# A change to a kernel

A Trainium2 kernel in raw Bass. Each change is traced through the code before it is run; then its result is given, and at the end why.

## The inputs

From the reference program:

~~~python
D_MODEL = 1024
BATCH = 1
SEQ = 512
DEPTH = 2
N_MEM = 256
HEAD_DIM = 64
ROPE_DIM = HEAD_DIM // 4
ROPE_THETA = 500000.0
RMS_EPS = 1e-6
N_TOK_HEADS = 12
N_MEM_HEADS = 4
MIX_WIDTH = (N_TOK_HEADS + N_MEM_HEADS) * HEAD_DIM
MEM_Q = N_MEM_HEADS * HEAD_DIM
D_FF = ((8 * D_MODEL // 3 + 255) // 256) * 256
Q_BLOCK = 128
DSA_KV_RANK = 128
DSA_NOPE = HEAD_DIM - ROPE_DIM
IDX_HEADS = 8
IDX_DIM = 64
DSA_TOPK_MAX = 256
DSA_COLS = [N_TOK_HEADS * HEAD_DIM, DSA_KV_RANK, ROPE_DIM,
            IDX_HEADS * IDX_DIM, IDX_DIM, IDX_HEADS, MEM_Q]
NSA_GROUPS = 2
NSA_HPG = N_TOK_HEADS // NSA_GROUPS
CMP_LEN = 32
CMP_STRIDE = 16
CMP_HIDDEN = 128
SLC_LEN = 64
SLC_TOP_MAX = 16
WIN = 512
NSA_Q_BLOCK = 64
FORCE_SCORE = 1e9
NSA_KV = NSA_GROUPS * HEAD_DIM
NSA_COLS = [N_TOK_HEADS * HEAD_DIM, NSA_KV, NSA_KV, NSA_KV, NSA_KV, NSA_KV, NSA_KV,
            N_TOK_HEADS * 3, MEM_Q]
N_A = (DEPTH + 1) // 2
N_B = DEPTH // 2
N_MIXERS = 2
N_GLA_LAYERS = (DEPTH + 1) // 2
def setup_inputs(seed=0):
    out = dict(first_inputs(seed))
    for name, value in second_inputs(seed + 1).items():
        if name != "x":
            out[name + "_2"] = value
    return out
def setup_inputs(seed=0):
    import zlib
    import numpy as np
    out = dict(_drawn_inputs(seed))
    spreads = {}
    factors = {'mem_norm': 8.0,
     'dsa_ckv_norm': 4.453,
     'nsa_cmp_pos_k': 64.0,
     'gla_b_gate_up_2': 8.0,
     'swa_sinks_2': 8.0,
     'ffn_norm': 3.913,
     'nsa_cmp_pos_v': 5.606,
     'nsa_cmp_k_w1': 4.038,
     'nsa_cmp_k_w2': 3.84}
    for name, (base, spread) in spreads.items():
        noise = np.random.default_rng([zlib.crc32(name.encode()), seed]).standard_normal(out[name].shape)
        drawn = base * np.exp(spread * noise) if base else spread * noise
        out[name] = __import__('jax').numpy.asarray(drawn.astype(out[name].dtype))
    for name, factor in factors.items():
        out[name] = (out[name] * factor).astype(out[name].dtype)
    return out
~~~

## The kernel

This version passes the check below. Parts that the changes do not touch are left out, as marked.

~~~python
from contextlib import ExitStack
import numpy as np
import concourse.bass as bass
from concourse import mybir
F32 = mybir.dt.float32
F32R = mybir.dt.float32r
BF16 = mybir.dt.bfloat16
I32 = mybir.dt.int32
ALU = mybir.AluOpType
ACT = mybir.ActivationFunctionType
AX = mybir.AxisListType
P = 128
SEQ, D, N_MEM, DEPTH = 512, 1024, 256, 2
KT = D // P
TT = SEQ // P
HD, ROPE = 64, 16
TOK_HEADS, MEM_HEADS = 12, 4
RANK, IDX_HEADS, IDX_DIM, TOPK = 128, 8, 64, 128
# ... lines 19 to 23 left out
GLA_HEADS, GLA_CHUNK = 4, 64
N_CHUNK = SEQ // GLA_CHUNK
GATE_NORM = 16.0
SWA_PAIRS = 8
EPS = 1e-6
# ... lines 29 to 32 left out
AHEAD = RING - 1
GAINS = ["attn0", "attn1", "ffn0", "ffn1", "final", "mem0", "mem1", "mixpre0", "mixpre1", "mixpost0",
# ... lines 35 to 43 stand in the diff
    jobs = [("sum.attn0", 0), ("ckv", 1), ("kidx", 1), ("ckvsum", 0), ("qidx0", 1), ("ckvinv", 0), ("rope.kidx", 0),
            ("qidx1", 1), ("memsum", 0), ("rope.qidx0", 0), ("qidx2", 1), ("meminv", 0), ("rope.qidx1", 0), ("qidx3", 1), ("rope.qidx2", 0)]
    jobs += [("widx", 1), ("rope.qidx3", 0), ("dsa_k", 1), ("widxT", 0), ("dsa_v", 0), ("rope.dsa_k", 0)]
# ... lines 47 to 51 left out
    for l in range(DEPTH):
        if l == 1:
# ... lines 54 to 58 left out
            jobs += [("rope.q1.3", 0), ("vsw.a", 0), ("rope.q1.4", 0), ("vsw.b", 2), ("rope.q1.5", 0), ("gates", 1)]
            jobs += [("qmem1.0", 1), ("gatesT", 0), ("qmem1.1", 1)]
        jobs += [(f"cat{l}.{j}", 0) for j in range(KT)]
# ... lines 62 to 73 stand in the diff
    for l in range(DEPTH):
        if l == 1:
            jobs += [(f"sq{j}", 1) for j in range(KT)] + [("sv", 1)] + [(f"sk{g}", 1) for g in range(2)] + [("svT", 0)]
# ... lines 77 to 88 left out
JOB, CHUNK, SMALL = {}, {}, {}
_chunks = _small = 0
for _n, (_name, _c) in enumerate(JOBS):
    JOB[_name], CHUNK[_name], SMALL[_name] = _n, _chunks, _small
    _chunks += _c
# ... lines 94 to 112 stand in the diff
PER_PAIR = {n: 18 if n.startswith("nsa") else 8 for n, _ in UNITS}
STREAMS = [[("dsa", 6, 0), ("mem0", 1, 0), ("mem0", 1, 1)],
# ... lines 115 to 132 left out
        follow = passes[n + 1] if n + 1 < len(passes) else None
# ... lines 134 to 151 left out
def program(nc, A):
    with ExitStack() as ctx:
        def sb(name, shape, dt=F32, where=ctx):
            return where.enter_context(nc.sbuf_tensor(name, shape, dt))
        def sem(name):
            return ctx.enter_context(nc.semaphore(name))
# ... lines 158 to 166 left out
            k_dsa = [sb(f"k_dsa_{part}", [P, SEQ], F32R, s) for part in ("hi", "lo")]
# ... lines 168 to 172 left out
                ckv = sb("ckv", [P, SEQ], where=s2)
# ... lines 174 to 177 left out
                widx = sb("widx", [P, TT, IDX_HEADS], where=s2)
# ... lines 179 to 192 left out
            k_nsa = [sb(f"k_nsa_{part}", [P, 4, SEQ], F32R, s) for part in ("hi", "lo")]
# ... lines 194 to 215 left out
            rstd_nsa = sb("rstd_nsa", [P, SEQ], where=s)
# ... lines 217 to 223 stand in the diff
            decay = sb("decay", [P, 4, N_CHUNK], where=s)
            with ExitStack() as s2:
                glr = sb("glr", [P, SEQ], where=s2)
                w_gate = sb("w_gate", [16, 4 * P], where=s2)
                g_ab = sb("g_ab", [P, SEQ], where=s2)
                g_la = sb("g_la", [P, SEQ], where=s2)
                g_cum = sb("g_cum", [P, SEQ], where=s2)
                g_exp = sb("g_exp", [P, SEQ], where=s2)
# ... lines 232 to 240 stand in the diff
            sk = sb("sk", [P, 2, SEQ], where=s)
            sv = sb("sv", [P, TT, P], where=s)
            k_swa = [sb(f"k_swa_{part}", [P, 2, SEQ], F32R, s) for part in ("hi", "lo")]
# ... lines 244 to 257 left out
        h_hi = sb("h_hi", [P, KT, SEQ], F32R)
        h_lo = sb("h_lo", [P, KT, SEQ], F32R)
        tmp = sb("tmp", [P, 2, SEQ])
        sq = sb("sq", [P, 2, SEQ])
        sqacc = sb("sqacc", [P, SEQ])
        diag = sb("diag", [P, SEQ])
        spare = sb("spare", [P, SEQ])
# ... lines 265 to 274 left out
        ones = sb("ones", [P, P])
        eps = sb("eps", [P, 1])
# ... lines 277 to 285 left out
        rinv = sb("rinv", [P, 9])
        oscale = sb("oscale", [P, 9])
        mean_sq = sb("mean_sq", [P, TT])
        both_gains = sb("both_gains", [P, KT])
        eps_out = sb("eps_out", [P, TT])
        root, inv_root = rinv[:, 0:TT], oscale[:, 0:TT]
        def gains_at(name, k):
            return cols[:, bass.ds(GAINS.index(name) * KT + k, 1)]
        def norm_tile(k):
            return (tmp, sq)[k // 2 % 2][:, k % 2, :]
# ... lines 296 to 298 left out
        bank = [ctx.enter_context(nc.psum_tensor(f"bank{b}", [P, SEQ], F32)) for b in range(8)]
# ... lines 300 to 304 left out
        def index_bank(n):
# ... lines 306 to 311 stand in the diff
            return bank[2 + n % 6][:, 0:2 * P]
        consts_in, mem_in, x_in = sem("consts_in"), sem("mem_in"), [sem("x_in0"), sem("x_in1")]
        cmp_in, gla_in = sem("cmp_in"), sem("gla_in")
        raw_loaded = [sem(f"raw_loaded{b}") for b in range(RAW)]
        hi_ready, lo_ready = sem("hi_ready"), sem("lo_ready")
        chunks_used = sem("chunks_used")
        small_done = sem("small_done")
        evacuated = [sem(f"evacuated{b}") for b in range(2)]
        consts_made = sem("consts_made")
        sq_done, sq_added = sem("sq_done"), sem("sq_added")
        h_made, h_rounded = sem("h_made"), sem("h_rounded")
        h_ready = [sem("h_ready_even"), sem("h_ready_odd")]
        diag_ready, root_ready = sem("diag_ready"), sem("root_ready")
        late_sum, late_inverse, swa_biased = sem("late_sum"), sem("late_inverse"), sem("swa_biased")
# ... lines 326 to 328 left out
        gain_rounded, gain_split = sem("gain_rounded"), [sem("gain_split_even"), sem("gain_split_odd")]
        gained_sq_done, gained_sq_added = sem("gained_sq_done"), sem("gained_sq_added")
        x_normed, m_scaled = sem("x_normed"), sem("m_scaled")
# ... lines 332 to 344 left out
        cat_rounded = sem("cat_rounded")
# ... lines 346 to 355 stand in the diff
            return cols[:, n:n + 1]
        def wait_evacuated(eng, name, later=0):
            n = JOB[name]
            eng.wait_ge(evacuated[n % 2], n // 2 + 1 + later)
        def wait_product(eng, name, later=0):
            chunks = dict(JOBS)[name]
            if chunks:
                eng.wait_ge(chunks_used, CHUNK[name] + chunks + later)
            else:
                eng.wait_ge(small_done, SMALL[name] + 1)
        def of(name):
            return bank[JOB[name] % 2]
# ... lines 368 to 418 left out
        def _(pool):
# ... lines 420 to 520 left out
            for j in range(6):
                pool.wait_ge(q_rounded, 2 * j + 2)
                for hh, (part, hi, lo) in enumerate(both_heads("dsa", j, q0[:, j, :])):
                    if j or hh:
                        pool.wait_ge(q_split, 2 * j + hh)
                    else:
                        pool.wait_ge(idx_added, 3 * IDX_HEADS)
# ... lines 528 to 534 stand in the diff
                pool.wait_ge(q_split, heads)
                attention_stream(pool, passes, attention_begin, pair_of_heads)
# ... lines 537 to 540 left out
        def _(pe):
            def bank_free(n, per=0, i=0):
                if per or n >= 2:
                    pe.wait_ge(evacuated[n % 2], n // 2 + per // 2 * i)
            def chunk_ready(t, per=0, i=0):
                pe.wait_ge(lo_ready, t + 1 + per * i)
            def three(out, w, xs, first, last, swap=False):
                (wh, wl), (xh, xl) = w, xs
                for n, (a, b) in enumerate(((wh, xh), (wh, xl), (wl, xh))):
                    if swap:
                        a, b = b, a
                    r = nc.tensor.matmul(out, a, b, start=first and n == 0, stop=last and n == 2)
                return r
# ... lines 554 to 563 left out
            def slot(t, k, width=P):
                return (w_hi[:, t % RING, k * P:k * P + width], w_lo[:, t % RING, k * P:k * P + width])
            def column_tile(name, hs=(h_hi, h_lo), n=SEQ, last=True, norm=None, cat=None):
                t = CHUNK[name]
                bank_free(JOB[name])
                chunk_ready(t)
                for k in range(0 if norm else KT):
                    if cat == "gla":
                        pe.wait_ge(go_split, k + 1)
                    elif cat:
                        wait_evacuated(pe, f"{cat}.{k}")
                    r = three(of(name)[:, 0:n], slot(t, k), (hs[0][:, k, :], hs[1][:, k, :]), k == 0, last and k == KT - 1)
                if norm:
                    r = after_norm(of(name)[:, 0:n], t, hs, norm)
                if last:
                    r.then_inc(chunks_used, 1)
# ... lines 580 to 605 left out
            def normed(name, k):
                if name in GAINED:
                    pe.wait_ge(gain_split[k % 2], KT // 2 * GAINED.index(name) + k // 2 + 1)
                    return
                pe.wait_ge(h_ready[k % 2], KT // 2 * NORMS.index(name) + k // 2 + 1)
# ... lines 611 to 619 left out
            def inverse_roots(job, n=SEQ):
                job = inverse_of(job)
                bank_free(JOB[job])
                pe.wait_ge(diag_ready, INVERSES.index(job) + 1)
                nc.tensor.matmul(of(job)[:, 0:n], ones[:, :], diag[:, 0:n], start=True, stop=True).then_inc(small_done, 1)
# ... lines 625 to 640 stand in the diff
                for a in range(TT):
                    r = nc.tensor.matmul(late_sum_bank[:, a:a + 1], sqacc[:, a * P:(a + 1) * P], ones[:, 0:1], start=True, stop=True)
# ... lines 643 to 649 stand in the diff
                wait_evacuated(pe, name)
                nc.tensor.matmul(of(job)[:, :], perm[:, :], rope_tile(name)[0], start=True, stop=True).then_inc(small_done, 1)
# ... lines 652 to 659 left out
            def scores(kind, pair, u, i):
# ... lines 661 to 803 left out
            column_tile("ckv", norm="attn0")
# ... lines 805 to 817 left out
            column_tile("qidx3")
            rope("qidx2")
            column_tile("widx")
# ... lines 821 to 854 left out
            for l in range(DEPTH):
# ... lines 856 to 910 left out
                concat(f"cat{l}", f"mem{l}", UNIT0[f"mem{l}"] + 16)
                for j in range(KT):
# ... lines 913 to 931 stand in the diff
                name = f"gket{h}"
                bank_free(JOB[name])
# ... lines 934 to 983 left out
            for l in range(DEPTH):
                if l == 1:
                    for j in range(KT):
                        column_tile(f"sq{j}", norm=None if j else "mixpre1")
# ... lines 988 to 997 left out
                    pe.wait_ge(k_split, 7)
# ... lines 999 to 1005 stand in the diff
                    if half:
                        sum_squares(f"mlppre{l}")
# ... lines 1008 to 1010 left out
        def _(act):
            following = [0]
            def split(t, per=0, i=0):
# ... lines 1014 to 1017 left out
            def split_ahead(t):
                while following[0] <= min(t + AHEAD, N_CHUNKS - 1):
                    split(following[0])
                    following[0] += 1
            def product(name, c=None):
                n = dict(JOBS)[name]
                if n:
                    split_ahead(CHUNK[name] + n - 1)
                wait_product(act, name)
            def move(name, out, src=None, func=ACT.Copy, **how):
                product(name)
                nc.scalar.activation(out, of(name)[:, 0:SEQ] if src is None else src, func, **how).then_inc(evacuated[JOB[name] % 2], 1)
            def square(k, name, src, n=SEQ, ready=None, later=0):
                b = 9 * SUMS.index(name)
                if b or k >= 2:
# ... lines 1033 to 1042 stand in the diff
                    return
                product(job)
                nc.scalar.activation(root[:, 0:n // P], of(job)[:, 0:n // P], ACT.Sqrt, scale=scale, bias=eps[:, 0:1]).then_inc(evacuated[JOB[job] % 2], 1)
            def round_norm(name, hi, n=SEQ):
                for k in range(KT):
                    act.wait_ge(h_made, KT * NORMS.index(name) + k + 1)
                    nc.scalar.activation(hi[:, k, :], norm_tile(k)[:, 0:n], ACT.Copy).then_inc(h_rounded, 1)
# ... lines 1050 to 1153 left out
            def down(prefix, per_tile, step, name, src):
                t0, n0 = CHUNK[f"{prefix}.0"], JOB[f"{prefix}.0"]
                def body(i, ahead):
                    for j in range(step):
                        for c in range(per_tile):
                            ahead(j * per_tile + c)
# ... lines 1160 to 1168 stand in the diff
                            nc.scalar.activation(tmp[:, j % 2, :], tile, ACT.Square,
                                                 scale=cols[:, bass.ds(GAINS.index("final") * KT + j + step * i, 1)]).then_inc(gained_sq_done, 1)
# ... lines 1171 to 1223 left out
            for l in range(DEPTH):
# ... lines 1225 to 1285 left out
                for j in range(KT):
                    split_ahead(CHUNK[f"wo{l}.{j}"])
                    wait_evacuated(act, f"wo{l}.{j}")
                    nc.scalar.activation(h_hi[:, j, :], x[:, j, :], ACT.Identity, scale=col(f"ffn{l}", j)).then_inc(gain_rounded, 1)
                    square(j, f"ffn{l}", x[:, j, :])
# ... lines 1291 to 1327 stand in the diff
                elif stage == "outputs":
                    for j in range(2):
# ... lines 1330 to 1333 left out
                        nc.scalar.activation(g_o[j][:, h, :], of(name)[:, :], ACT.Copy).then_inc(act_step, 1)
                        nc.scalar.activation(sq[:, j, :], of(name)[:, :], ACT.Square).then_inc(evacuated[JOB[name] % 2], 1)
# ... lines 1336 to 1345 stand in the diff
                    root_late("mixpre1")
# ... lines 1347 to 1377 left out
        def _(dve):
            steps = [0]
            def step(ins):
                steps[0] += 1
                ins.then_inc(dve_step, 1)
                dve.wait_ge(dve_step, steps[0])
# ... lines 1384 to 1399 left out
            def on_diagonal(by_token, a=TT):
# ... lines 1401 to 1413 stand in the diff
            def inverse(job, n=SEQ):
# ... lines 1415 to 1417 left out
            def release(job):
                dve.sem_inc(evacuated[JOB[inverse_of(job)] % 2], 1)
            def norm(name, src, hi, lo, rstd, n=SEQ):
                b = NORMS.index(name)
# ... lines 1422 to 1428 stand in the diff
                        dve.wait_ge(h_ready[part], KT // 2 * b)
                whole(0)
                whole(1)
                for k in range(0, KT, 2):
                    if k + 2 < KT:
                        whole(k + 2)
                    dve.wait_ge(h_rounded, KT * b + k + 1)
                    nc.vector.tensor_tensor(lo[:, k, :], norm_tile(k)[:, 0:n], hi[:, k, :].bitcast(F32), ALU.subtract).then_inc(h_ready[0], 1)
                    if k + 2 < KT:
                        whole(k + 3)
                dve.wait_ge(h_made, KT * (b + 1))
# ... lines 1440 to 1575 left out
            def concat(prefix, n):
                hi, lo = concat_of(n)
# ... lines 1578 to 1581 left out
            def rest_late(name, k):
                dve.wait_ge(gain_rounded, KT * GAINED.index(name) + k + 1)
                nc.vector.scalar_tensor_tensor(h_lo[:, k, :], x[:, k, :], col(name, k), h_hi[:, k, :].bitcast(F32),
                                               ALU.mult, ALU.subtract).then_inc(gain_split[k % 2], 1)
            def inverse_late(name, out):
# ... lines 1587 to 1593 stand in the diff
                with dve.Fori(0, FT // 2) as i:
                    for f in range(2):
# ... lines 1596 to 1625 left out
            def down(prefix, per_tile, step_, name, dst, add):
# ... lines 1627 to 1630 left out
                with dve.Fori(0, KT // step_) as i:
                    for j in range(step_):
                        b = bank[(n0 + j) % 2][:, :]
                        d = dst[:, bass.ds(step_ * i + j, 1), :].rearrange("p a n -> p (a n)")
# ... lines 1635 to 1644 stand in the diff
                            dve.wait_ge(gained_sq_done, j + 1 + step_ * i)
                            dve.wait_ge(gained_sq_added, j + 2 + step_ * i)
                            nc.vector.tensor_tensor(spare[:, :], spare[:, :], tmp[:, j % 2, :], ALU.add).then_inc(gained_sq_added, 1)
# ... lines 1648 to 1665 left out
            nc.vector.scalar_tensor_tensor(ckv_n[:, :], ckv[:, :], col("ckv"), rstd, ALU.mult, ALU.mult).then_inc(ckv_normed, 1)
# ... lines 1667 to 1693 left out
            for l in range(DEPTH):
                if l == 1:
# ... lines 1696 to 1703 left out
                    for c, s_ in enumerate("kv"):
                        for g in range(2):
# ... lines 1706 to 1710 left out
                            for half in range(2):
# ... lines 1712 to 1716 left out
                                ins = nc.vector.tensor_tensor(out, win, pos, ALU.add)
# ... lines 1718 to 1733 left out
                for j in range(KT):
                    name = f"wo{l}.{j}"
                    wait_product(dve, name)
                    nc.vector.tensor_tensor(x[:, j, :], x[:, j, :], of(name)[:, :], ALU.add).then_inc(evacuated[JOB[name] % 2], 1)
                    rest_late(f"ffn{l}", j)
                    add_square(j, f"ffn{l}")
                inverse_late(f"ffn{l}", rstd_late)
# ... lines 1741 to 1767 stand in the diff
                dve.wait_ge(g_exped, 3 * h + 2)
                wait_evacuated(dve, f"gq{h}")
                nc.vector.tensor_copy(decay[:, h, :], g_exp[:, :].rearrange("p (n c) -> p n c", c=GLA_CHUNK)[:, :, GLA_CHUNK - 1])
                nc.vector.scalar_tensor_tensor(gq[:, h, :], gq[:, h, :], float(P) ** -0.5, g_exp[:, :], ALU.mult, ALU.mult).then_inc(g_gated, 1)
                nc.vector.tensor_tensor(k_inv[:, h, :], gk[:, h, :], g_inv[:, :], ALU.mult).then_inc(g_gated, 1)
# ... lines 1773 to 1778 stand in the diff
                name = f"gatt{h}"
                wait_product(dve, name)
                nc.vector.copy_predicated(attT[:, h % 2, :, :], gla_mask[:, :].unsqueeze(1).to_broadcast([P, TT, P]),
                                          of(name)[:, :].rearrange("p (a n) -> p a n", a=TT)).then_inc(evacuated[JOB[name] % 2], 1)
                for n in range(N_CHUNK - 1):
# ... lines 1784 to 1787 left out
                    if n:
                        dve.wait_ge(state_made, (N_CHUNK - 2) * h + n)
                        ins = nc.vector.scalar_tensor_tensor(state[:, h % 2, n + 1, :], state[:, h % 2, n, :], decay[:, h, n:n + 1], state_bank(n),
# ... lines 1791 to 1797 left out
            def gla_norm(h):
                wait_product(dve, f"goinv{h}")
                rstd = of(f"goinv{h}")
                for j in range(2):
# ... lines 1802 to 1816 stand in the diff
                elif stage == "norm":
# ... lines 1818 to 1909 left out
    q, ckv, k_rope, q_idx, k_idx, w_idx, q_mem = np.split(w, np.cumsum([768, 128, 16, 512, 64, 8]).tolist(), 1)
# ... lines 1911 to 1920 left out
        gate, upw = np.split(v["ffn_w_in"][l], 2, 1)
# ... lines 1922 to 1924 left out
    q, k, vv, g, glr = np.split(w, np.cumsum([512, 512, 1024, 1024]).tolist(), 1)
# ... lines 1926 to 1938 left out
    inv = 500000.0 ** (-np.arange(0, ROPE, 2, dtype=np.float64) / ROPE)
# ... lines 1940 to 1961 left out
        for name, src in (("attn", "attn_norm"), ("ffn", "ffn_norm"), ("mem", "mem_norm"), ("mixpre", "ln_mix_pre_2"),
                          ("mixpost", "ln_mix_post_2"), ("mlppre", "ln_mlp_pre_2"), ("mlppost", "ln_mlp_post_2")):
# ... lines 1964 to 1986 left out
def build(nc, arrays):
    A = {n[3:]: nc.dram_tensor(n, a.shape, mybir.dt.from_np(a.dtype), kind="ExternalInput").ap() for n, a in arrays.items()}
# ... lines 1989 to 1998 left out
~~~

## The check

Each version is built for the chip and then run in the instruction-level simulator with its race detector on. The run must end, and the outputs must be finite and agree with the reference within bounds. A version can fail by a data race, a semaphore race, a deadlock, NaN or inf, wrong values, a read of memory that it has not written, or a refusal by the build. The simulator fills memory that was never written with NaN and refuses most reads of bytes that still belong to an earlier tile.

## Change 1, to the kernel above

~~~diff
--- before.py
+++ after.py
@@ -35,9 +35,9 @@
          "mixpost1", "mlppre0", "mlppre1", "mlppost0", "mlppost1", "swa_b_out", "swa_b_q"]
 EXTRA = ["ckv", "gla_b0", "gla_b1", "gla_b2", "gla_b3", "gla_n0", "gla_n1", "swa_bk0", "swa_bk1", "swa_bv"]
 N_COLS = len(GAINS) * KT + len(EXTRA)
-GLA_STAGES = [("gate", 0), ("gate", 1), ("scores", 0), ("gate", 2), ("scores", 1), ("gate", 3), ("outputs", 0), ("gate", 4), ("scores", 2), ("sum", 0),
-              ("outputs", 1), ("gate", 5), ("norm", 0), ("scores", 3), ("sum", 1), ("outputs", 2), ("gate", 6), ("norm", 1), ("sum", 2),
-              ("outputs", 3), ("gate", 7), ("norm", 2), ("split", 0), ("sum", 3), ("split", 1), ("norm", 3), ("split", 2), ("split", 3)]
+GLA_STAGES = [("scores", 0), ("gate", 0), ("scores", 1), ("gate", 1), ("outputs", 0), ("gate", 2), ("scores", 2), ("sum", 0), ("outputs", 1),
+              ("gate", 3), ("norm", 0), ("scores", 3), ("sum", 1), ("outputs", 2), ("gate", 4), ("norm", 1), ("sum", 2), ("outputs", 3),
+              ("gate", 5), ("norm", 2), ("split", 0), ("sum", 3), ("gate", 6), ("split", 1), ("split", 2), ("gate", 7), ("norm", 3), ("split", 3)]
 def inverse_of(job):
     return job.replace("sum", "inv")
 def plan():
@@ -62,12 +62,9 @@
         jobs += [(f"wo{l}.{j}", 1) for j in range(KT)]
         jobs += [(f"up{l}.{j}", 1) for j in range(2 * FT)]
         jobs += [(f"down{l}.{j}", 3) for j in range(KT)]
-        if l == 1:
-            jobs += [("sum.final", 0)]
-    jobs += [("glr", 1), ("gk0", 1), ("inv.x", 0)]
-    jobs += [(f"gk{h}", 1) for h in range(1, 4)] + [(f"gq{h}", 1) for h in range(4)]
+    jobs += [("glr", 1)] + [(f"gk{h}", 1) for h in range(4)] + [(f"gq{h}", 1) for h in range(4)]
     for h in range(4):
-        jobs += [(f"gz{h}", 0), (f"gv{h}.a", 0), (f"gv{h}.b", 2)]
+        jobs += [(f"gv{h}.a", 0), (f"gv{h}.b", 2)]
     for stage, h in GLA_STAGES:
         jobs += {"gate": [(f"gg{h}", 1)], "scores": [(f"gket{h}", 0), (f"gatt{h}", 0), (f"gds{h}", 0)],
                  "outputs": [(f"go{h}.{j}", 0) for j in range(2)], "sum": [(f"gosum{h}", 0)], "norm": [(f"goinv{h}", 0)], "split": []}[stage]
@@ -94,19 +91,21 @@
     _small += _c == 0
 N_CHUNKS = _chunks
 INVERSES = [name for name, _ in JOBS if "inv" in name]
-for _late, _next in (("ffn0", "final"), ("attn1", "final"), ("ffn1", "final"), ("mixpre1", "mixpost1")):
-    INVERSES.insert(INVERSES.index(f"inv.{_next}"), f"inv.{_late}")
-GAINED = ["ffn0", "attn1", "ffn1", "mlppre0", "mixpre1", "mlppre1"]
+for _late in ("ffn0", "attn1", "ffn1", "mixpre0", "x"):
+    INVERSES.insert(INVERSES.index("goinv0"), f"inv.{_late}")
+INVERSES.insert(INVERSES.index("inv.mixpost1"), "inv.mixpre1")
+GAINED = ["ffn0", "attn1", "ffn1", "mixpre0", "mlppre0", "mixpre1", "mlppre1"]
 AFTER_ADD = ["mlppre0", "mixpre1", "mlppre1"]
 FOLLOWED = {"mixpost0": "mlppre0", "mlppost0": "mixpre1", "mixpost1": "mlppre1"}
-ROOTED = ["ffn0", "attn1", "ffn1", "final", "mlppost0", "mixpre1", "mlppost1"]
-LATE = ["ffn0", "attn1", "ffn1", "mixpre1"]
-FIRST = {"attn0": "ckv", "mem0": "qidx3", "mem1": "widx", "mixpre0": "glr",
+ROOTED = ["ffn0", "attn1", "ffn1", "mixpre0", "mlppost0", "mixpre1", "mlppost1"]
+LATE = ["ffn0", "attn1", "ffn1", "mixpre0", "mixpre1"]
+SPREAD = ["ffn0", "attn1", "ffn1", "mixpre0", "x", "mixpre1"]
+FIRST = {"attn0": "ckv", "mem0": "qidx3", "mem1": "widx",
          "mlppre0": "mup00.0", "mixpre1": "sq0", "mlppre1": "mup10.0"}
 SUMS = ["attn0", "mem", "ffn0", "attn1", "ffn1", "final", "mixpost0", "mlppre0", "mlppost0",
         "mixpre1", "mixpost1", "mlppre1", "mlppost1"]
 SUMMED = ["mixpost0", "mlppost0", "mixpost1", "mlppost1"]
-NORMS = ["attn0", "mem0", "mem1", "mixpre0"]
+NORMS = ["attn0", "mem0", "mem1"]
 UNITS = [("dsa", 48), ("mem0", 16), ("nsa0", 54), ("nsa1", 54), ("mem1", 16), ("swa0", 32), ("swa1", 32)]
 UNIT0 = {n: sum(c for _, c in UNITS[:k]) for k, (n, _) in enumerate(UNITS)}
 STAGED = {"dsa": 0, "mem0": 12, "nsa0": 16, "nsa1": 22, "mem1": 28, "swa0": 32, "swa1": 40}
@@ -217,7 +216,9 @@
         with ExitStack() as s:
             gq = sb("gq", [P, 4, SEQ], where=s)
             gk = sb("gk", [P, 4, SEQ], where=s)
-            gv = sb("gv", [P, TT, D], where=s)
+            with ExitStack() as s2:
+                gv = sb("gv", [P, TT, D], where=s2)
+            gla_hi = sb("gla_hi", [P, KT, SEQ], F32R, s)
             gsilu = sb("gsilu", [P, KT, SEQ], where=s)
             gla_mask = sb("gla_mask", [P, P], I32, s)
             k_inv = sb("k_inv", [P, 4, SEQ], where=s)
@@ -232,9 +233,11 @@
                 g_inv = sb("g_inv", [P, SEQ], where=s2)
                 g_end = sb("g_end", [P, SEQ], where=s2)
                 g_reset = sb("g_reset", [P, SEQ], where=s2)
-            k_endT = sb("k_endT", [P, 2, TT, P], where=s)
-            state = sb("state", [P, 2, N_CHUNK, 2 * P], where=s)
-            attT = sb("attT", [P, 2, TT, P], where=s)
+            with ExitStack() as s2:
+                k_endT = sb("k_endT", [P, 2, TT, P], where=s2)
+                state = sb("state", [P, 2, N_CHUNK, 2 * P], where=s2)
+                attT = sb("attT", [P, 2, TT, P], where=s2)
+            gla_lo = sb("gla_lo", [P, KT, SEQ], F32R, s)
             g_o = [gk, k_inv]
         with ExitStack() as s:
             sq_q = sb("sq_q", [P, KT, SEQ], where=s)
@@ -306,6 +309,7 @@
             return bank[2 + n % 6]
         late_sum_bank, late_inverse_bank = bank[6], bank[7]
         rstd_late = spare
+        x_root_bank, gate_bank = bank[5], bank[2:5] + bank[6:7]
         def concat_of(n):
             return (cat_hi, cat_lo) if n < 2 else (h_hi, h_lo)
         def state_bank(n):
@@ -346,10 +350,12 @@
         cmp_built, gelu_done = sem("cmp_built"), sem("gelu_done")
         g_absed, g_logged, g_cummed, g_exped, g_ended, g_gated = (sem("g_absed"), sem("g_logged"), sem("g_cummed"),
                                                                   sem("g_exped"), sem("g_ended"), sem("g_gated"))
+        gz_ready, k_normed, g_silu = sem("gz_ready"), sem("k_normed"), sem("g_silu")
         g_diffed, gds_ready, state_made = sem("g_diffed"), sem("gds_ready"), sem("state_made")
         go_made, go_rounded, go_split = sem("go_made"), sem("go_rounded"), sem("go_split")
         std_ready = sem("std_ready")
         dve_step, act_step = sem("dve_step"), sem("act_step")
+        mean_made = sem("mean_made")
         relu_done, stored = sem("relu_done"), sem("stored")
         def col(name, k=0):
             n = GAINS.index(name) * KT + k if name in GAINS else len(GAINS) * KT + EXTRA.index(name)
@@ -528,7 +534,7 @@
                     nc.gpsimd.tensor_tensor(lo, part, hi.bitcast(F32), ALU.subtract).then_inc(q_split, 1)
             pool.wait_ge(q_split, 12)
             for passes, after, heads, names in ((STREAMS[0], "wo0.0", 12, []),
-                                                (STREAMS[1], "wo1.0", 24, ["mixpre0", "mlppre0", "mixpre1"]),
+                                                (STREAMS[1], "wo1.0", 24, ["mlppre0", "mixpre1"]),
                                                 (STREAMS[2], "mix1.0", 40, ["mlppre1"])):
                 rests(start, CHUNK[after] + AHEAD)
                 start = CHUNK[after] + AHEAD
@@ -625,16 +631,6 @@
             def sum_squares(name, n=SEQ):
                 b = 9 * SUMS.index(name)
                 pe.wait_ge(sq_added, b + 9)
-                if name == "final":
-                    pe.wait_ge(gained_sq_added, KT + 2)
-                    bank_free(JOB["sum.final"])
-                    for n, src in enumerate((sqacc, spare)):
-                        for a in range(TT):
-                            r = nc.tensor.matmul(of("sum.final")[:, n * TT + a:n * TT + a + 1], src[:, a * P:(a + 1) * P], ones[:, 0:1],
-                                                 start=True, stop=True)
-                    r.then_inc(small_done, 1)
-                    inverse_roots("sum.final")
-                    return
                 sum_of("memsum" if name == "mem" else f"sum.{name}", [sqacc], n, name not in GAINED and name != "mem")
             def sum_late(name):
                 pe.wait_ge(sq_added, 9 * (SUMS.index(name) + 1))
@@ -643,7 +639,7 @@
                 r.then_inc(late_sum, 1)
             def inverse_late(name):
                 pe.wait_ge(diag_ready, INVERSES.index(f"inv.{name}") + 1)
-                nc.tensor.matmul(late_inverse_bank[:, :], ones[:, :], diag[:, :], start=True, stop=True).then_inc(late_inverse, 1)
+                nc.tensor.matmul((x_root_bank if name == "x" else late_inverse_bank)[:, :], ones[:, :], diag[:, :], start=True, stop=True).then_inc(late_inverse, 1)
             def rope(name):
                 job = f"rope.{name}"
                 bank_free(JOB[job])
@@ -913,19 +909,32 @@
                     column_tile(f"wo{l}.{j}", (cat_hi, cat_lo), cat=None if j else f"cat{l}")
                 up_late(f"up{l}", 2 * FT, f"ffn{l}")
                 down(f"down{l}", act_hi, act_lo, FT, 3, 4, FT * l)
-            sum_squares("final")
             column_tile("glr", norm="mixpre0")
-            column_tile("gk0")
-            inverse_roots("inv.x")
-            for h in range(1, 4):
+            pe.wait_ge(sq_added, 9 * (SUMS.index("final") + 1))
+            pe.wait_ge(gained_sq_added, KT + 2)
+            for n, src in enumerate((sqacc, spare)):
+                for a in range(TT):
+                    r = nc.tensor.matmul(late_sum_bank[:, n * TT + a:n * TT + a + 1], src[:, a * P:(a + 1) * P], ones[:, 0:1], start=True, stop=True)
+            r.then_inc(late_sum, 1)
+            t = CHUNK["gk0"]
+            bank_free(JOB["gk0"])
+            chunk_ready(t)
+            for k in range(KT):
+                if k == 6:
+                    inverse_late("mixpre0")
+                r = three(of("gk0")[:, :], slot(t, k), (h_hi[:, k, :], h_lo[:, k, :]), k == 0, k == KT - 1)
+            r.then_inc(chunks_used, 1)
+            column_tile("gk1")
+            inverse_late("x")
+            pe.wait_ge(gla_in, 32)
+            pe.wait_ge(k_normed, 1)
+            for h in range(4):
+                nc.tensor.matmul(gate_bank[h][:, :], w_gate[:, h * P:(h + 1) * P], glr[0:16, :], start=True, stop=True).then_inc(gz_ready, 1)
+            for h in range(2, 4):
                 column_tile(f"gk{h}")
             for h in range(4):
                 column_tile(f"gq{h}")
-            pe.wait_ge(gla_in, 32)
             for h in range(4):
-                bank_free(JOB[f"gz{h}"])
-                wait_evacuated(pe, "glr")
-                nc.tensor.matmul(of(f"gz{h}")[:, :], w_gate[:, h * P:(h + 1) * P], glr[0:16, :], start=True, stop=True).then_inc(small_done, 1)
                 token_tiles(f"gv{h}.a", 0, (0, 1))
                 token_tiles(f"gv{h}.b", 2, (2, 3))
             def gla_scores(h):
@@ -999,7 +1008,7 @@
                     attention_stream(pe, STREAMS[2], attention_begin, pair_of_heads)
                     concat("scat", "swa1", UNIT0["swa1"] + 32)
                 for j in range(KT):
-                    column_tile(f"mix{l}.{j}", cat=None if j else "scat" if l else "gla")
+                    column_tile(f"mix{l}.{j}", (h_hi, h_lo) if l else (gla_hi, gla_lo), cat=None if j else "scat" if l else "gla")
                 sum_squares(f"mixpost{l}")
                 for half in range(2):
                     up(f"mup{l}{half}", HALF_FT, f"mlppre{l}")
@@ -1033,10 +1042,6 @@
                     act.wait_ge(sq_added, b + k if k >= 2 else b)
                 nc.scalar.activation(sq[:, k % 2, 0:n], src, ACT.Square).then_inc(sq_done, 1)
             def deviation(job, n=SEQ, scale=1.0):
-                if job == "sum.final":
-                    wait_evacuated(act, job)
-                    nc.scalar.activation(rinv[:, 0:2 * TT], oscale[:, 0:2 * TT], ACT.Sqrt, bias=eps[:, 0:1]).then_inc(root_ready, 1)
-                    return
                 if job[4:] in ROOTED:
                     wait_evacuated(act, job)
                     nc.scalar.activation(root[:, :], inv_root[:, :], ACT.Sqrt).then_inc(root_ready, 1)
@@ -1160,9 +1165,10 @@
                         act.wait_ge(evacuated[(n0 + j) % 2], (n0 + j) // 2 + 1 + step // 2 * i)
                         act.wait_ge(sq_added, 9 * SUMS.index(name) + j + step * i)
                         tile = src[:, bass.ds(step * i + j, 1), :].rearrange("p a n -> p (a n)")
-                        if name == "attn1":
+                        if name in ("attn1", "final"):
+                            scale = gains_at(name, j + step * i) if name == "attn1" else both_gains[:, bass.ds(j + step * i, 1)]
                             nc.scalar.activation(h_hi[:, bass.ds(step * i + j, 1), :].rearrange("p a n -> p (a n)"), tile, ACT.Identity,
-                                                 scale=gains_at(name, j + step * i)).then_inc(gain_rounded, 1)
+                                                 scale=scale).then_inc(gain_rounded, 1)
                         nc.scalar.activation(sq[:, j % 2, :], tile, ACT.Square).then_inc(sq_done, 1)
                         if name == "final":
                             act.wait_ge(gained_sq_added, j + 1 + step * i)
@@ -1291,37 +1297,44 @@
                 root_late(f"ffn{l}")
                 up_gated(l)
                 down(f"down{l}", 3, 4, "attn1" if l == 0 else "final", x)
-            deviation("sum.final")
             act.dma_start(w_gate[:, :], A["w_gate"]).then_inc(gla_in, 16)
             act.dma_start(gla_mask[:, :], A["gla_mask"]).then_inc(gla_in, 16)
-            round_norm("mixpre0", h_hi)
             move("glr", glr[:, :])
+            split_ahead(CHUNK["gk0"])
+            act.wait_ge(mean_made, 1)
+            nc.scalar.activation(rinv[:, 0:2 * TT], oscale[:, 0:2 * TT], ACT.Sqrt, bias=eps[:, 0:1]).then_inc(root_ready, 1)
+            for h in range(1, 4):
+                split_ahead(CHUNK[f"gk{h}"])
             for h in range(4):
-                move(f"gk{h}", gk[:, h, :])
-            for h in range(4):
-                move(f"gq{h}", gq[:, h, :])
-            for h in range(4):
-                product(f"gz{h}")
+                split_ahead(CHUNK[f"gq{h}"])
+                act.wait_ge(gz_ready, h + 1)
                 if h:
-                    act.wait_ge(g_cummed, 2 * h)
-                nc.scalar.activation(g_ab[:, :], of(f"gz{h}")[:, :], ACT.Abs, bias=col(f"gla_b{h}")).then_inc(g_absed, 1)
+                    act.wait_ge(g_cummed, 3 * h)
+                nc.scalar.activation(g_ab[:, :], gate_bank[h][:, :], ACT.Abs, bias=col(f"gla_b{h}")).then_inc(g_absed, 1)
                 act.wait_ge(g_absed, h + 1)
                 nc.scalar.activation(g_ab[:, :], g_ab[:, :], ACT.Exp, scale=-1.0).then_inc(act_step, 1)
                 act.wait_ge(act_step, 2 + h)
                 nc.scalar.activation(g_ab[:, :], g_ab[:, :], ACT.Ln, bias=1.0).then_inc(g_logged, 1)
-                name = f"gv{h}.a"
-                move(name, gv[:, 0:2, 2 * h * P:(2 * h + 2) * P], of(name)[:, :].rearrange("p (a n) -> p a n", a=2))
-                act.wait_ge(g_cummed, 2 * h + 2)
+                act.wait_ge(g_cummed, 3 * h + 3)
                 act.wait_ge(g_gated, 3 * h)
                 nc.scalar.activation(g_exp[:, :], g_cum[:, :], ACT.Exp, scale=1.0 / GATE_NORM).then_inc(g_exped, 1)
                 nc.scalar.activation(g_inv[:, :], g_cum[:, :], ACT.Exp, scale=-1.0 / GATE_NORM).then_inc(g_exped, 1)
                 act.wait_ge(g_diffed, h + 1)
                 nc.scalar.activation(g_end[:, :], g_end[:, :], ACT.Exp, scale=1.0 / GATE_NORM).then_inc(g_exped, 1)
-                name = f"gv{h}.b"
-                move(name, gv[:, 2:4, 2 * h * P:(2 * h + 2) * P], of(name)[:, :].rearrange("p (a n) -> p a n", a=2))
+            act.wait_ge(diag_ready, INVERSES.index("inv.mixpre0") + 1)
+            for h in range(4):
+                for part, first in (("a", 0), ("b", 2)):
+                    name = f"gv{h}.{part}"
+                    product(name)
+                    for n in range(2):
+                        r = nc.scalar.activation(gv[:, first + n, 2 * h * P:(2 * h + 2) * P], of(name)[:, n * 2 * P:(n + 1) * 2 * P], ACT.Identity,
+                                                 scale=mean_sq[:, first + n:first + n + 1])
+                    r.then_inc(evacuated[JOB[name] % 2], 1)
             for stage, h in GLA_STAGES:
                 if stage == "gate":
-                    move(f"gg{h}", gsilu[:, h, :], func=ACT.Silu)
+                    product(f"gg{h}")
+                    wait_evacuated(act, f"gg{h}")
+                    nc.scalar.activation(gsilu[:, h, :], gsilu[:, h, :], ACT.Silu).then_inc(g_silu, 1)
                 elif stage == "scores":
                     name = f"gket{h}"
                     move(name, k_endT[:, h % 2, :, :], of(name)[:, :].rearrange("p (a n) -> p a n", a=TT))
@@ -1336,10 +1349,10 @@
                 elif stage == "sum":
                     deviation(f"gosum{h}", scale=float(KT // 2))
                 elif stage == "split":
-                    wait_product(act, f"gg{KT - 1}")
+                    wait_product(act, "go3.1")
                     for j in range(2):
                         act.wait_ge(go_made, 2 * h + j + 1)
-                        nc.scalar.activation(h_hi[:, 2 * h + j, :], gsilu[:, 2 * h + j, :], ACT.Copy).then_inc(go_rounded, 1)
+                        nc.scalar.activation(gla_hi[:, 2 * h + j, :], gsilu[:, 2 * h + j, :], ACT.Copy).then_inc(go_rounded, 1)
             for l in range(DEPTH):
                 if l == 1:
                     split_ahead(CHUNK["sq0"])
@@ -1401,13 +1414,12 @@
                 nc.vector.scalar_tensor_tensor(diag[:, 0:a * P].rearrange("p (a n) -> p a n", a=a), ident[:, :].unsqueeze(1).to_broadcast([P, a, P]),
                                                float(D), by_token[:, 0:a].unsqueeze(2).to_broadcast([P, a, P]), ALU.mult, ALU.mult).then_inc(diag_ready, 1)
             def roots_of_two_norms():
-                job = "sum.final"
-                wait_product(dve, job)
-                step(nc.vector.tensor_scalar(mean_sq[:, :], of(job)[:, 0:TT], EPS, None, ALU.add))
+                dve.wait_ge(late_sum, LATE.index("mixpre0") + 1)
+                step(nc.vector.tensor_scalar(mean_sq[:, :], late_sum_bank[:, 0:TT], EPS, None, ALU.add))
                 step(nc.vector.reciprocal(mean_sq[:, :], mean_sq[:, :]))
-                nc.vector.tensor_copy(oscale[:, 0:TT], of(job)[:, 0:TT])
-                nc.vector.tensor_tensor(oscale[:, TT:2 * TT], of(job)[:, TT:2 * TT], mean_sq[:, :], ALU.mult).then_inc(evacuated[JOB[job] % 2], 1)
-                dve.wait_ge(root_ready, ROOTED.index("final") + 1)
+                nc.vector.tensor_copy(oscale[:, 0:TT], late_sum_bank[:, 0:TT])
+                nc.vector.tensor_tensor(oscale[:, TT:2 * TT], late_sum_bank[:, TT:2 * TT], mean_sq[:, :], ALU.mult).then_inc(mean_made, 1)
+                dve.wait_ge(root_ready, ROOTED.index("mixpre0") + 1)
                 step(nc.vector.reciprocal(oscale[:, 0:2 * TT], rinv[:, 0:2 * TT]))
                 step(nc.vector.tensor_tensor(mean_sq[:, :], oscale[:, 0:TT], oscale[:, TT:2 * TT], ALU.mult))
                 on_diagonal(mean_sq)
@@ -1422,7 +1434,7 @@
                 def whole(k):
                     if k >= 4:
                         dve.wait_ge(h_ready[k % 2], KT // 2 * b + k // 2 - 1)
-                    nc.vector.scalar_tensor_tensor(norm_tile(k)[:, 0:n], src[:, k, :], both_gains[:, k:k + 1] if name == "mixpre0" else col(name, k),
+                    nc.vector.scalar_tensor_tensor(norm_tile(k)[:, 0:n], src[:, k, :], col(name, k),
                                                    rstd, ALU.mult, ALU.mult).then_inc(h_made, 1)
                 if b:
                     for part in range(2):
@@ -1587,7 +1599,7 @@
                 dve.wait_ge(root_ready, ROOTED.index(name) + 1)
                 step(nc.vector.reciprocal(inv_root, root))
                 on_diagonal(inv_root)
-                dve.wait_ge(late_inverse, LATE.index(name) + 1)
+                dve.wait_ge(late_inverse, SPREAD.index(name) + 1)
                 step(nc.vector.tensor_copy(out[:, :], late_inverse_bank[:, :]))
             def up_gated(l):
                 n0, t0 = JOB[f"up{l}.0"], CHUNK[f"up{l}.0"]
@@ -1635,10 +1647,12 @@
                         dve.wait_ge(chunks_used, t0 + (j + 1) * per_tile + step_ * per_tile * i)
                         ins = nc.vector.tensor_tensor(d, d, b, ALU.add) if add else nc.vector.tensor_copy(d, b)
                         ins.then_inc(evacuated[(n0 + j) % 2], 1)
-                        if name == "attn1":
-                            dve.wait_ge(gain_rounded, KT * GAINED.index(name) + j + 1 + step_ * i)
+                        if name in ("attn1", "final"):
+                            follow = "attn1" if name == "attn1" else "mixpre0"
+                            scale = gains_at(name, j + step_ * i) if name == "attn1" else both_gains[:, bass.ds(j + step_ * i, 1)]
+                            dve.wait_ge(gain_rounded, KT * GAINED.index(follow) + j + 1 + step_ * i)
                             hi, lo = (part[:, bass.ds(step_ * i + j, 1), :].rearrange("p a n -> p (a n)") for part in (h_hi, h_lo))
-                            nc.vector.scalar_tensor_tensor(lo, d, gains_at(name, j + step_ * i), hi.bitcast(F32),
+                            nc.vector.scalar_tensor_tensor(lo, d, scale, hi.bitcast(F32),
                                                            ALU.mult, ALU.subtract).then_inc(gain_split[j % 2], 1)
                         add_square(j, name, per=step_, i=i)
                         if name == "final":
@@ -1741,27 +1755,37 @@
                 up_gated(l)
                 down(f"down{l}", 3, 4, "attn1" if l == 0 else "final", x, True)
             roots_of_two_norms()
-            wait_product(dve, "inv.final")
-            norm("mixpre0", x, h_hi, h_lo, of("inv.final")[:, :])
-            release("sum.final")
+            dve.wait_ge(late_inverse, SPREAD.index("mixpre0") + 1)
+            step(nc.vector.tensor_copy(rstd_late[:, :], late_inverse_bank[:, :]))
             on_diagonal(oscale)
-            wait_product(dve, "inv.x")
-            for k in range(KT):
-                nc.vector.scalar_tensor_tensor(x[:, k, :], x[:, k, :], col("final", k), of("inv.x")[:, :], ALU.mult, ALU.mult).then_inc(x_normed, 1)
-            dve.wait_ge(x_normed, KT)
-            release("inv.x")
+            wait_evacuated(dve, "glr")
+            nc.vector.tensor_tensor(glr[0:16, :], glr[0:16, :], rstd_late[0:16, :], ALU.mult).then_inc(k_normed, 1)
+            def normed(name, out):
+                wait_product(dve, name)
+                nc.vector.tensor_tensor(out, of(name)[:, :], rstd_late[:, :], ALU.mult).then_inc(evacuated[JOB[name] % 2], 1)
+            def x_normed_by(ks):
+                for k in ks:
+                    nc.vector.scalar_tensor_tensor(x[:, k, :], x[:, k, :], col("final", k), x_root_bank[:, :], ALU.mult, ALU.mult).then_inc(x_normed, 1)
+            normed("gk0", gk[:, 0, :])
             step(nc.vector.memset(g_reset[:, :], 1.0))
             step(nc.vector.memset(g_reset[:, :].rearrange("p (n c) -> p n c", c=GLA_CHUNK)[:, :, 0:1], 0.0))
+            normed("gk1", gk[:, 1, :])
+            dve.wait_ge(late_inverse, SPREAD.index("x") + 1)
+            x_normed_by(range(0, 4))
+            normed("gk2", gk[:, 2, :])
+            x_normed_by(range(4, 6))
+            normed("gk3", gk[:, 3, :])
+            x_normed_by(range(6, 8))
             for h in range(4):
-                name = f"gz{h}"
+                normed(f"gq{h}", gq[:, h, :])
                 dve.wait_ge(g_absed, h + 1)
-                nc.vector.tensor_scalar(g_la[:, :], of(name)[:, :], col(f"gla_b{h}"), 0.0, ALU.add, ALU.min).then_inc(evacuated[JOB[name] % 2], 1)
-                wait_evacuated(dve, name)
+                nc.vector.tensor_scalar(g_la[:, :], gate_bank[h][:, :], col(f"gla_b{h}"), 0.0, ALU.add, ALU.min).then_inc(g_cummed, 1)
+                dve.wait_ge(g_cummed, 3 * h + 1)
                 dve.wait_ge(g_logged, h + 1)
                 nc.vector.tensor_tensor(g_la[:, :], g_la[:, :], g_ab[:, :], ALU.subtract).then_inc(g_cummed, 1)
-                dve.wait_ge(g_cummed, 2 * h + 1)
+                dve.wait_ge(g_cummed, 3 * h + 2)
                 nc.vector.tensor_tensor_scan(g_cum[:, :], g_reset[:, :], g_la[:, :], 0.0, ALU.mult, ALU.add).then_inc(g_cummed, 1)
-                dve.wait_ge(g_cummed, 2 * h + 2)
+                dve.wait_ge(g_cummed, 3 * h + 3)
                 cum = g_cum[:, :].rearrange("p (n c) -> p n c", c=GLA_CHUNK)
                 last = cum[:, :, GLA_CHUNK - 1:GLA_CHUNK].to_broadcast([P, N_CHUNK, GLA_CHUNK])
                 nc.vector.tensor_tensor(g_end[:, :].rearrange("p (n c) -> p n c", c=GLA_CHUNK), last, cum, ALU.subtract).then_inc(g_diffed, 1)
@@ -1773,6 +1797,7 @@
                 dve.wait_ge(g_exped, 3 * h + 3)
                 nc.vector.tensor_tensor(gk[:, h, :], gk[:, h, :], g_end[:, :], ALU.mult).then_inc(g_gated, 1)
             dve.wait_ge(g_gated, 12)
+            dve.wait_ge(x_normed, KT)
             dve.wait_ge(gla_in, 32)
             step(nc.vector.memset(attT[:, :, :, :], 0.0))
             def gla_scores(h):
@@ -1802,15 +1827,17 @@
                     step(nc.vector.scalar_tensor_tensor(tmp[:, j, :], g_o[j][:, h, :], col(f"gla_n{j}"), rstd[:, :], ALU.mult, ALU.mult))
                     if j:
                         release(f"gosum{h}")
-                    wait_evacuated(dve, f"gg{2 * h + j}")
+                    dve.wait_ge(g_silu, 2 * h + j + 1)
                     nc.vector.tensor_tensor(gsilu[:, 2 * h + j, :], tmp[:, j, :], gsilu[:, 2 * h + j, :], ALU.mult).then_inc(go_made, 1)
             def gla_split(h):
                 for j in range(2):
                     k = 2 * h + j
                     dve.wait_ge(go_rounded, k + 1)
-                    nc.vector.tensor_tensor(h_lo[:, k, :], gsilu[:, k, :], h_hi[:, k, :].bitcast(F32), ALU.subtract).then_inc(go_split, 1)
+                    nc.vector.tensor_tensor(gla_lo[:, k, :], gsilu[:, k, :], gla_hi[:, k, :].bitcast(F32), ALU.subtract).then_inc(go_split, 1)
             for stage, h in GLA_STAGES:
-                if stage == "scores":
+                if stage == "gate":
+                    normed(f"gg{h}", gsilu[:, h, :])
+                elif stage == "scores":
                     gla_scores(h)
                 elif stage == "sum":
                     roots_on_diagonal(f"gosum{h}")
~~~

### Trace

1. Hunks in order.
- `GLA_STAGES`: same stage names, with gates moved later and `split` 2 before `norm` 3.
- `plan`: `sum.final`, `inv.x` and the four `gz` jobs go, shifting JOB and SMALL numbers and bank parity.
- Name tables: `mixpre0` enters GAINED, ROOTED and LATE and leaves NORMS and FIRST; SPREAD is new.
- Buffers: `gla_hi` on `gv`'s bytes; `gla_lo` on those of `k_endT` and part of `state`.
- Banks: `x_root_bank` = 5, `gate_bank` = 2, 3, 4, 6.
- Semaphores: `gz_ready`, `k_normed`, `g_silu`, `mean_made`.
- Pool: `mixpre0` leaves one name list.
- PE: sums into bank 6, roots into 7 and 5, gates early; mix0 reads `gla_hi/gla_lo`.
- ACT: `down` "final" also rounds into `h_hi`; glr raw, Sqrt on `mean_made`, gv scaled by `mean_sq`, Silu in place, split into `gla_hi`.
- DVE: residual in `down`, products times `rstd_late`, `g_cummed` three per head.

2. Do the order-indexed counts agree? Late sums run ffn0, attn1, ffn1, mixpre0, mixpre1; `late_sum` is 4 for mixpre0. `late_inverse` is raised by ffn0, attn1, ffn1, mixpre0 (4), x (5), mixpre1 (6), and SPREAD has that order. `diag_ready` entries are inserted before `goinv0` as ffn0, attn1, ffn1, mixpre0, x; DVE calls `on_diagonal(mean_sq)` then `on_diagonal(oscale)`. `root_ready` is 4 for mixpre0. The planner lines that generate `inv.final` are left out, so its disappearance with `sum.final` cannot be confirmed.

3. `down1`, "final". ACT waits for `evacuated`, writes `h_hi` tile 0 and raises `gain_rounded` to 25; DVE waits 8·3+0+1 = 25. A middle tile (i=1, j=0) waits 29 and the last (i=1, j=3) waits 32. `gain_split[j % 2]` gains four per parity, which matches `KT // 2 * 3 + k // 2 + 1` (13 to 16). Then mlppre0 starts at index 4. Are `h_hi/h_lo` still being read by up1? Products of down1 follow those matmuls in PE order, so the `evacuated` wait covers it. The writer of `both_gains` is left out; ACT is now a second reader of it.

4. `w_gate` and `gla_mask` DMAs lost the `sum.final` wait ahead of them. Could they land on bytes that down1 still reads? ACT's last trip in `down` waits for down1.7 to be evacuated, and DVE does that after `chunks_used` shows PE finished it. That closes the gap.

5. Two-norm section, PE: glr, sums to bank 6 columns 0–7, `late_sum` 4. DVE reads bank 6 and raises `mean_made`; ACT, after glr is moved and `split_ahead(CHUNK["gk0"])`, takes Sqrt. Does that split hang? It needs the slot of chunk glr, already used. DVE then writes `diag`; PE inside gk0 at k == 6 writes bank 7, a different bank from gk0's, so the open group's has_written bits are safe: the Trainium skill's PSUM page limits a `first_mm` clear to the one bank. ACT's next `split_ahead` needs gk0 used, which depends only on the root already given. No cycle.

6. `diag` is rewritten for x only after `late_inverse` ≥ 4. `spare` is overwritten by `rstd_late` after PE read it (`late_sum` 4). PE reaches bank 5 after gk1, and DVE waits for 5 before reading it. `k_normed` follows `wait_evacuated(dve, "glr")`, and PE waits for `k_normed` before reading `glr[0:16]`. Bank 6, reused as `gate_bank[3]`, was read before `mean_made`, earlier on DVE than `k_normed`.

7. Bank hand-off: gk2 needs gk0 evacuated, gk3 needs gk1, gq0 needs gk2; DVE performs these in that order and asks nothing of ACT before gq0. `evacuated` now has increments from ACT (glr, gv) and DVE (gk, gq). Can they mix? gv0.a has gq2's parity, and PE's `bank_free` for gv0.a waits on gq2 before ACT can see the product. Each value has one origin.

8. Gate loop. h=0: Abs reads bank 2, DVE reads it after `g_absed` ≥ 1, so no two engines touch the bank together. `g_cummed` goes 1, 2, 3; ACT waits 3. h=1 starts at `g_cummed` ≥ 3, so `g_ab` is free. h=3: 10, 11, 12 and ACT waits 12. `g_exp` is guarded by `g_gated` ≥ 3h. `gk` is now written by DVE and later read by DVE: the wait on `evacuated` for gq{h} comes from a later DVE instruction in a strict FIFO queue, and a semaphore wait is what the skill's VectorE page asks for on same-engine reads.

9. gv: `mean_sq[p, a]` is the factor of token a·128+p, and `gv[:, first + n]` holds that token tile; the four 256-column halves match. ACT waits for `diag_ready` of mixpre0, raised after the `step` that wrote `mean_sq`. Its scale is an SBUF [P, 1] operand. x, k, q, glr, gates and v each get the factor once.

10. State banks. Could PE's first gds write bank 5 while `x_normed_by` reads it, or bank 6 while h=3 reads it? gds consumes `k_endT`, which ACT writes in "scores" 0, after all four gate trips including `g_cummed` ≥ 12. Those DVE instructions follow the `x_normed` ones. Covered. The same chain protects `glr` and `w_gate` under `k_endT`, and DVE's `g_gated` ≥ 12 protects the temporaries under `state`.

11. Stages. Norm 0 needs `g_silu` 1, 2; gates 0–4 precede it. Norm 2 needs 5, 6 and gate 5 precedes it. Norm 3 needs 7, 8 and gates 6, 7 precede it. Split 1 waits `go_made` 4 (norm 1), split 2 waits 6 (norm 2), split 3 waits 8 after norm 3. PE, ACT and DVE walk one list. DVE writes `gsilu`, ACT waits `evacuated`, DVE waits `g_silu`.

12. Aliases. `gv` is 4·1024·4 = 16384 bytes, `gla_hi` 8·512·4 = 16384. `gla_lo` spans `k_endT` (4096) and 12288 bytes of `state`. Are PE reads of these over? ACT's `wait_product(act, "go3.1")` covers every gds and go, and DVE writes `gla_lo` only after `go_rounded`. `h_hi` stays intact for gg7.

13. mix0 now reads region bytes instead of `h_hi/h_lo`. Its output buffer is in lines left out, so an overlap with `gla_hi` or `gla_lo` cannot be excluded, nor shown. `sk` and `k_swa` do overlap `gla_hi`, but they are written only in layer 1, long after.

14. Weighing: no printed line yields a fault. The riskiest new access is ACT's write of `gla_hi` over `gv`, closed by `wait_product(act, "go3.1")`; the residual doubt is the hidden mix output buffer and planner. The forecast is a pass.

Verdict before the run: it passes the check (chance of passing: 80 in 100).

### Result

The version passed the check. It also gave the right result on a Trainium2 chip.

## Why change 1 passed

A near version deadlocked:

~~~text
DeadlockException: Deadlock detected!
simulate(): machine quiescent with 14 timeline(s) still parked — deadlock:
  Core 0: PE waits for ACT, ACT waits for PE.
  The program has branches, so an instruction said to be still to come may never run.
  Core 0: PE is stuck at I-6860 (EventSemaphore, just before kernel.py:626): evacuated1 (Sem113) is 130 and must be >= 131. ACT I-11580 (Activation, kernel.py:1046) would add 1, but comes 4 instructions after I-11575, where ACT is stuck; 36 more instructions would add to it.
  Core 0: ACT is stu
~~~

From that version to this one:

~~~diff
--- before.py
+++ after.py
@@ -38,5 +38,5 @@
 GLA_STAGES = [("scores", 0), ("gate", 0), ("scores", 1), ("gate", 1), ("outputs", 0), ("gate", 2), ("scores", 2), ("sum", 0), ("outputs", 1),
               ("gate", 3), ("norm", 0), ("scores", 3), ("sum", 1), ("outputs", 2), ("gate", 4), ("norm", 1), ("sum", 2), ("outputs", 3),
-              ("gate", 5), ("norm", 2), ("split", 0), ("sum", 3), ("gate", 6), ("split", 1), ("norm", 3), ("gate", 7), ("split", 2), ("split", 3)]
+              ("gate", 5), ("norm", 2), ("split", 0), ("sum", 3), ("gate", 6), ("split", 1), ("split", 2), ("gate", 7), ("norm", 3), ("split", 3)]
 def inverse_of(job):
     return job.replace("sum", "inv")
@@ -217,5 +217,7 @@
             gq = sb("gq", [P, 4, SEQ], where=s)
             gk = sb("gk", [P, 4, SEQ], where=s)
-            gv = sb("gv", [P, TT, D], where=s)
+            with ExitStack() as s2:
+                gv = sb("gv", [P, TT, D], where=s2)
+            gla_hi = sb("gla_hi", [P, KT, SEQ], F32R, s)
             gsilu = sb("gsilu", [P, KT, SEQ], where=s)
             gla_mask = sb("gla_mask", [P, P], I32, s)
@@ -232,7 +234,9 @@
                 g_end = sb("g_end", [P, SEQ], where=s2)
                 g_reset = sb("g_reset", [P, SEQ], where=s2)
-            k_endT = sb("k_endT", [P, 2, TT, P], where=s)
-            state = sb("state", [P, 2, N_CHUNK, 2 * P], where=s)
-            attT = sb("attT", [P, 2, TT, P], where=s)
+            with ExitStack() as s2:
+                k_endT = sb("k_endT", [P, 2, TT, P], where=s2)
+                state = sb("state", [P, 2, N_CHUNK, 2 * P], where=s2)
+                attT = sb("attT", [P, 2, TT, P], where=s2)
+            gla_lo = sb("gla_lo", [P, KT, SEQ], F32R, s)
             g_o = [gk, k_inv]
         with ExitStack() as s:
@@ -1005,5 +1009,5 @@
                     concat("scat", "swa1", UNIT0["swa1"] + 32)
                 for j in range(KT):
-                    column_tile(f"mix{l}.{j}", cat=None if j else "scat" if l else "gla")
+                    column_tile(f"mix{l}.{j}", (h_hi, h_lo) if l else (gla_hi, gla_lo), cat=None if j else "scat" if l else "gla")
                 sum_squares(f"mixpost{l}")
                 for half in range(2):
@@ -1346,8 +1350,8 @@
                     deviation(f"gosum{h}", scale=float(KT // 2))
                 elif stage == "split":
-                    wait_product(act, f"gg{KT - 1}")
+                    wait_product(act, "go3.1")
                     for j in range(2):
                         act.wait_ge(go_made, 2 * h + j + 1)
-                        nc.scalar.activation(h_hi[:, 2 * h + j, :], gsilu[:, 2 * h + j, :], ACT.Copy).then_inc(go_rounded, 1)
+                        nc.scalar.activation(gla_hi[:, 2 * h + j, :], gsilu[:, 2 * h + j, :], ACT.Copy).then_inc(go_rounded, 1)
             for l in range(DEPTH):
                 if l == 1:
@@ -1830,5 +1834,5 @@
                     k = 2 * h + j
                     dve.wait_ge(go_rounded, k + 1)
-                    nc.vector.tensor_tensor(h_lo[:, k, :], gsilu[:, k, :], h_hi[:, k, :].bitcast(F32), ALU.subtract).then_inc(go_split, 1)
+                    nc.vector.tensor_tensor(gla_lo[:, k, :], gsilu[:, k, :], gla_hi[:, k, :].bitcast(F32), ALU.subtract).then_inc(go_split, 1)
             for stage, h in GLA_STAGES:
                 if stage == "gate":
~~~

Most fragile is ACT's first `split`, which sits before `("sum", 3)` in `GLA_STAGES`. Its wait must name a product PE reaches without ACT's `deviation` for that sum. In this version it is `wait_product(act, "go3.1")`. PE issues that product in `("outputs", 3)`, before split 0, so ACT goes on to `deviation("gosum3", ...)`.

The near version waited for `gg7` there, with `("gate", 7)` after `("sum", 3)` and `("norm", 3)`. PE must issue `goinv3` before `gg7`, and `bank_free` for `goinv3` needs `gosum3` evacuated, two jobs earlier. Only ACT's `deviation` does that, after split 0. The message fits: PE lacks one increment of `evacuated1` (130, needs 131), and ACT I-11580 would supply it 4 instructions after ACT's stuck point. The ACT wait itself is cut off, but the message says that ACT waits for PE. In split 0 the only wait on PE is the one for `gg7`, and `gosum3` comes before `goinv3` on PE, so the code leaves only `gg7`. The kernel before the change kept `("gate", 7)` ahead of split 0 and sum 3.

The `gg7` wait protected `h_hi`, which gates still read. Hence `gla_hi` and `gla_lo`: they lie over `gv`, `k_endT` and part of `state`, whose last PE reads end with `go3.1`; mix0 reads the new pair. The rule is in-order issue plus the semaphore counts in the code, confirmed by the message.

The trace in hindsight. The forecast was right. Step 12 decided it, naming `go3.1` as the end of the aliased reads, but it did not ask whether PE reaches that product before ACT must serve `gosum3`; step 11 covered only `go_made` and `g_silu`. Step 11 is false in "gates 0–4 precede it": only gates 0–3 stand before norm 0, which is enough. Step 9 is false in "x, k, q, glr, gates and v each get the factor once": x takes the root spread from `oscale`, the others the `mean_sq` product. Steps 2, 3, 5 and 13 rested partly on left-out lines (planner, `both_gains`, the wait in `split`, mix output). The simulator and chip results settle these for this version.

To carry over. When a stage order is changed, check for each engine's wait on another engine's product that the producer can reach it without work the waiting engine issues later; a wait that guards a write against a buffer's remaining readers can be shortened only if the last reads of the bytes written are still covered, as here after that write has been moved to a buffer whose last reads end sooner.
